# A change to a kernel

A Trainium2 kernel in Tile. Each change is traced through the code before it is run; then its result is given, and at the end why.

## The inputs

From the reference program:

~~~python
D_MODEL = 1024
BATCH = 1
SEQ = 256
DEPTH = 2
GRID_W = 64
CTX_LEN = 256
CHUNK = 64
N_MIXERS = 2
RET_HEADS = 4
RET_QK = D_MODEL
RET_V = 2 * D_MODEL
RET_DK = RET_QK // RET_HEADS
RET_DV = RET_V // RET_HEADS
RET_IN = 2 * RET_QK + 2 * RET_V
GLA_HEADS = 4
GLA_K = D_MODEL // 2
GLA_V = D_MODEL
GLA_DK = GLA_K // GLA_HEADS
GLA_DV = GLA_V // GLA_HEADS
GLA_GATE_RANK = 16
GLA_TAU = 16.0
GLA_IN = 2 * GLA_K + 2 * GLA_V + 2 * GLA_GATE_RANK
D_FF = ((8 * D_MODEL // 3 + 255) // 256) * 256
N_EXPERTS = 8
TOP_K = 2
D_FF_EXPERT = 7 * D_MODEL // 2
ROPE_BASE = 10000.0
EPS = 1e-6
N_RET = (DEPTH + 1) // 2
N_GLA = DEPTH // 2
kernel_name = 'hybrid_retention_gla_moe_prefix_dit'
_drawn_inputs = setup_inputs
def setup_inputs(seed: int = 0) -> dict:
    key = jax.random.key(seed)
    keys = iter(jax.random.split(key, 32))
    f32 = jnp.float32
    d = D_MODEL
    def nrm(shape, scale):
        return jax.random.normal(next(keys), shape, f32) * scale
    base_decay = jnp.log(-jnp.log1p(-(2.0 ** (-5.0 - jnp.arange(RET_HEADS, dtype=f32)))))
    return {
        'x': nrm((BATCH, SEQ, d), 1.0),
        'c': nrm((BATCH, d), 1.0),
        'ctx': nrm((BATCH, CTX_LEN, d), 1.0),
        'c_ctx': nrm((d,), 1.0),
        'ada_w': nrm((DEPTH, d, 6 * d), 0.5 * d ** -0.5),
        'ada_b': nrm((DEPTH, 6 * d), 0.02),
        'norm_mix_g': 1.0 + nrm((DEPTH, d), 0.02),
        'norm_ffn_g': 1.0 + nrm((DEPTH, d), 0.02),
        'final_g': 1.0 + nrm((d,), 0.02),
        'ret_w_in': nrm((N_RET, d, RET_IN), d ** -0.5),
        'ret_log_decay': base_decay[None, None, :] + nrm((N_RET, 2, RET_HEADS), 0.1),
        'ret_gn_w': 1.0 + nrm((N_RET, RET_V), 0.02),
        'ret_gn_b': nrm((N_RET, RET_V), 0.02),
        'ret_w_out': nrm((N_RET, RET_V, d), RET_V ** -0.5),
        'gla_w_in': nrm((N_GLA, d, GLA_IN), d ** -0.5),
        'gla_w_gate_up': nrm((N_GLA, 2, GLA_GATE_RANK, GLA_K), GLA_GATE_RANK ** -0.5),
        'gla_b_gate': nrm((N_GLA, 2, GLA_K), 0.1),
        'gla_norm_g': 1.0 + nrm((N_GLA, GLA_V), 0.02),
        'gla_w_out': nrm((N_GLA, GLA_V, d), GLA_V ** -0.5),
        'ffn_w_gate': nrm((N_RET, d, D_FF), d ** -0.5),
        'ffn_w_up': nrm((N_RET, d, D_FF), d ** -0.5),
        'ffn_w_down': nrm((N_RET, D_FF, d), D_FF ** -0.5),
        'moe_w_router': nrm((N_GLA, d, N_EXPERTS), d ** -0.5),
        'moe_w_gate': nrm((N_GLA, N_EXPERTS, d, D_FF_EXPERT), d ** -0.5),
        'moe_w_up': nrm((N_GLA, N_EXPERTS, d, D_FF_EXPERT), d ** -0.5),
        'moe_w_down': nrm((N_GLA, N_EXPERTS, D_FF_EXPERT, d), D_FF_EXPERT ** -0.5),
    }
def setup_inputs(seed=0):
    import zlib
    import numpy as np
    out = dict(_drawn_inputs(seed))
    spreads = {}
    factors = {'norm_mix_g': 3.826,
     'norm_ffn_g': 4.301,
     'final_g': 3.003,
     'ret_gn_w': 8.0,
     'ret_gn_b': 8.0,
     'gla_b_gate': 5.438,
     'gla_norm_g': 8.0}
    for name, (base, spread) in spreads.items():
        noise = np.random.default_rng([zlib.crc32(name.encode()), seed]).standard_normal(out[name].shape)
        drawn = base * np.exp(spread * noise) if base else spread * noise
        out[name] = jnp.asarray(drawn.astype(out[name].dtype))
    for name, factor in factors.items():
        out[name] = (out[name] * factor).astype(out[name].dtype)
    return out
~~~

## The kernel

This version passes the check below. Parts that the changes do not touch are left out, as marked.

~~~python
from contextlib import ExitStack
import concourse.bass as bass
import concourse.tile as tile
from concourse import mybir
from concourse._compat import with_exitstack
F32 = mybir.dt.float32
F32R = mybir.dt.float32r
AF = mybir.ActivationFunctionType
OP = mybir.AluOpType
P = 128
D = 1024
KT = D // P
NTOK = 512
DFF = 2816
EPS = 1e-6
STREAMS = ((0, slice(256, 512)), (1, slice(0, 256)))
@with_exitstack
def tile_hybrid(ctx: ExitStack, tc: tile.TileContext, a, out, stages=("ret", "ffn", "gla", "moe"), dbg=None):
    nc = tc.nc
    dbg = dbg or {}
    cp = ctx.enter_context(tc.tile_pool(name="cp", bufs=1))
    wp = ctx.enter_context(tc.tile_pool(name="wp", bufs=3))
    def wraw(src):
        raw = wp.tile([P, 2048], F32, tag="raw", name="raw", bufs=4)
        k = src.shape[1]
        v = raw[:, :k * src.shape[2]].rearrange("p (k n) -> p k n", k=k)
        nc.sync.dma_start(v, src)
        return v
    def wsplit(src):
        raw = wraw(src)
        k = src.shape[1]
        hi = wp.tile([P, 2048], F32R, tag="whi", name="whi")[:, :k * src.shape[2]].rearrange("p (k n) -> p k n", k=k)
        lo = wp.tile([P, 2048], F32R, tag="wlo", name="wlo")[:, :k * src.shape[2]].rearrange("p (k n) -> p k n", k=k)
        nc.scalar.copy(hi, raw)
        nc.vector.tensor_sub(lo, raw, hi.bitcast(F32))
        return hi, lo
    def rows(w, r0, nr, c0, ncol):
        return w[r0:r0 + nr, c0:c0 + ncol].rearrange("(k p) n -> p k n", p=P)
    def mm3(ps, lh, ll, rh, rl, first, last):
        nc.tensor.matmul(ps, lh, rh, start=first, stop=False)
        nc.tensor.matmul(ps, lh, rl, start=False, stop=False)
        nc.tensor.matmul(ps, ll, rh, start=False, stop=last)
    base = cp.tile([P, 258], F32, name="base")
    vec = cp.tile([P, 128], F32, name="vec")
# ... lines 45 to 53 left out
    adab = cp.tile([96, 128], F32, name="adab")
    nc.scalar.dma_start(adab, a["ada_b"].rearrange("l (r p) -> (l r) p", p=P))
    ident = base[:, 0:128]
    selb = base[:, 128:256]
    sel2 = base[:, 256:258]
    ones = cp.tile([P, P], F32, name="ones")
    nc.vector.memset(ones, 1.0 / D)
    epsc = cp.tile([P, 1], F32, name="epsc")
    nc.vector.memset(epsc, EPS)
    act = ExitStack()
    ap = act.enter_context(tc.tile_pool(name="ap", bufs=1, side="right", reuse_waits="tile"))
    xT = ap.tile([P, KT, NTOK], F32, name="xT")
    hh = ap.tile([P, KT, NTOK], F32R, name="hh")
    hl = ap.tile([P, KT, NTOK], F32R, name="hl")
    vecT = cp.tile([P, 128], F32, name="vecT")
    adabT = cp.tile([P, 96], F32, name="adabT")
    cT = cp.tile([P, KT, 32], F32, name="cT")
    nc.vector.memset(cT, 0.0)
    mods = [cp.tile([P, 48, 2], F32, name=f"mod{i}") for i in range(2)]
    tp = ctx.enter_context(tc.tile_pool(name="tp", bufs=3))
    one1 = cp.tile([1, P], F32, name="one1")
    nc.vector.memset(one1, 1.0)
    state = {}
    def new_ps(name="ps", bufs=6, tag="ps"):
        return state["pp"].tile([P, 512], F32, tag=tag, name=name, bufs=bufs)
    def gain(layer, which, base_col):
        A = cp.tile([P, KT, 2], F32, name=f"A{layer}{which}")
        g = vecT[:, base_col:base_col + 8].unsqueeze(2).to_broadcast([P, KT, 2])
        sc = mods[layer][:, which * 24 + 8:which * 24 + 16, :]
        nc.vector.scalar_tensor_tensor(A, sc, 1.0, g, OP.add, OP.mult)
        return A
    def ada_chunk(layer, c, row=None):
        ps = new_ps("psada")
        for hf in range(2):
# ... lines 88 to 91 left out
        part = tp.tile([P, 512], F32, tag="sq", name="part")
# ... lines 93 to 101 left out
    def gate_row(c):
        def row(part):
            cs = slice((c - 10) * 512, (c - 9) * 512)
            ps = new_ps("psrow")
            abrow = tp.tile([P, 512], F32, tag="sq", name="abrow")[0:1, :]
            nc.scalar.dma_start(abrow, a["ada_b"][1:2, c * 512:c * 512 + 512])
            nc.tensor.matmul(ps, selb, part, start=True, stop=False)
            nc.tensor.matmul(ps, one1, abrow, start=False, stop=True)
            nc.scalar.copy(state["g2b"][:, cs], ps)
        return row
    def rstd_from(ps, n):
        w = wp.tile([P, 2048], F32, tag="raw", name="nrm", bufs=4)
        t, r, u = (w[:, i * NTOK:i * NTOK + n] for i in range(3))
        nc.scalar.activation(t, ps, AF.Sqrt, bias=epsc)
        nc.vector.reciprocal(r, t)
        nc.vector.scalar_tensor_tensor(u, ps, EPS, r, OP.add, OP.mult)
        nc.vector.tensor_tensor(u, u, r, OP.mult)
        nc.vector.tensor_scalar(u, u, -0.5, 1.5, OP.mult, OP.add)
        nc.vector.tensor_tensor(r, r, u, OP.mult)
        return r
    def norm(layer, which, A, streams):
# ... lines 123 to 125 left out
        ps = new_ps("psms")
        for kt in range(KT):
            sq = tp.tile([P, NTOK], F32, tag="sq", name="sq")
# ... lines 129 to 131 left out
        for kt in range(KT):
            tmp = tp.tile([P, NTOK], F32, tag="sq", name="tmp")
            for s, sl in streams:
                B = mods[layer][:, which * 24 + kt, s:s + 1]
# ... lines 136 to 140 left out
    def add_gated(mt, ps, layer, which, streams, off=0):
        for s, sl in streams:
            g = mods[layer][:, which * 24 + 16 + mt, s:s + 1]
            nc.vector.scalar_tensor_tensor(xT[:, mt, sl], ps[:, sl.start - off:sl.stop - off], g, xT[:, mt, sl],
                                           OP.mult, OP.add)
    with ExitStack() as ph:
        state["pp"] = ph.enter_context(tc.tile_pool(name="pp", bufs=8, space=bass.MemoryType.PSUM))
        ctxt = wraw(a["ctx"][0].rearrange("(t p) n -> p t n", p=P))
        latt = wraw(a["x"][0].rearrange("(t p) n -> p t n", p=P))
        ps = new_ps("psv")
# ... lines 151 to 153 left out
        for kt in range(KT):
# ... lines 155 to 159 left out
        ps = new_ps("psv2")
# ... lines 161 to 166 left out
        A = gain(0, 0, 16)
        if "ret" in stages:
# ... lines 169 to 172 left out
            A = gain(0, 1, 32)
            norm(0, 1, A, STREAMS)
            ffn(tc, nc, a, locals(), new_ps, wsplit, rows, mm3, add_gated)
        if "gla" in stages:
# ... lines 177 to 181 left out
            A = gain(1, 0, 24)
# ... lines 183 to 189 left out
        if "moe" in stages:
            if "xT_in2" in dbg:
                nc.sync.dma_start(xT, dbg["xT_in2"])
            gp = ctx.enter_context(tc.tile_pool(name="g2p", bufs=1, reuse_waits="tile"))
            g2b = state["g2b"] = gp.tile([P, D], F32, name="g2b")
            for c in (10, 11):
                ada_chunk(1, c, gate_row(c))
            A = gain(1, 1, 40)
# ... lines 198 to 201 left out
def retention(tc, nc, a, env, new_ps, wsplit, wraw, rows, mm3, add_gated, ada_chunk):
    hh, hl, vecT, ident, cp, tp, epsc = (env[k] for k in ("hh", "hl", "vecT", "ident", "cp", "tp", "epsc"))
    w_in = a["ret_w_in"][0]
    w_out = a["ret_w_out"][0]
    with ExitStack() as ph:
        rp = ph.enter_context(tc.tile_pool(name="rp", bufs=1, reuse_waits="tile"))
        rope = rp.tile([P, 2, 2, 256], F32, name="rope")
        nc.scalar.dma_start(rope, a["k_rope"])
        ld = rp.tile([P, 2, 4], F32, name="ld")
        nc.scalar.dma_start(ld, a["ret_log_decay"][0].unsqueeze(0).to_broadcast([P, 2, 4]))
        lg = rp.tile([P, 2, 4], F32, name="lg")
        nc.scalar.activation(lg, ld, AF.Exp)
        nc.vector.tensor_scalar(lg, lg, -1.0, None, OP.mult)
        lg256 = rp.tile([P, 2, 4], F32, name="lg256")
        nc.vector.tensor_scalar(lg256, lg, 256.0, None, OP.mult)
        def mask(h):
            tab = wraw(a["k_ret"])
            dm = rp.tile([P, 384], F32, tag="dm", name="dm")
            cm = rp.tile([P, 384], F32, tag="cm", name="cm")
            e = [tp.tile([P, NTOK], F32, tag="sq", name=f"e{i}")[:, :384] for i in range(2)]
# ... lines 222 to 227 left out
            e = [tp.tile([P, NTOK], F32, tag="sq", name=f"x{i}")[:, :384] for i in range(2)]
            nc.scalar.activation(e[0], tab[:, 0, :], AF.Exp, scale=f, bias=lg256[:, 0, h:h + 1])
            nb = rp.tile([P, 1], F32, tag="nb", name="nb")
# ... lines 231 to 236 left out
        def qk_proj(h):
            res = []
            for which, c0 in (("q", h * 256), ("k", 3072 + h * 256)):
                wh, wl = wsplit(rows(w_in, 0, D, c0, 256))
                t = rp.tile([P, 2, NTOK], F32, tag="t" + which, name="t" + which)
                for dt in range(2):
# ... lines 243 to 247 left out
                    sw = rp.tile([P, 256], F32, tag="sw", name="sw")
# ... lines 249 to 255 left out
        def scores(qT, kT, dm, cm):
            pc = rp.tile([P, 2, NTOK], F32, tag="pc", name="pc")
            pl = rp.tile([P, 2, 256], F32, tag="pl", name="pl")
# ... lines 259 to 272 left out
        def v_proj(h):
            v = rp.tile([P, 4, 512], F32, tag="v", name="v")
# ... lines 275 to 285 left out
        def pv(pc, pl, v):
            o = rp.tile([P, 4, 512], F32, tag="o", name="o")
            for tt in range(4):
# ... lines 289 to 294 left out
                st = rp.tile([P, 6], F32, tag="st", name="st", bufs=2)
                mv = rp.tile([P, 2], F32, tag="mv", name="mv", bufs=2)
# ... lines 297 to 299 left out
                w = rp.tile([P, 4], F32, tag="w4", name="w4", bufs=2)
# ... lines 301 to 309 left out
        def g_proj(h):
            g = rp.tile([P, 4, NTOK], F32, tag="g", name="g")
            for hf in range(2):
                wh, wl = wsplit(rows(w_in, 0, D, 1024 + h * 512 + hf * 256, 256))
                for m in range(2):
                    ps = new_ps()
                    ms = slice(m * 128, m * 128 + 128)
                    for kt in range(KT):
                        mm3(ps, wh[:, kt, ms], wl[:, kt, ms], hh[:, kt, :], hl[:, kt, :], kt == 0, kt == KT - 1)
                    nc.scalar.activation(g[:, hf * 2 + m, :], ps, AF.Silu)
            return g
        def gated(h, o, g):
            oh = rp.tile([P, 4, NTOK], F32R, tag="oh", name="oh")
            ol = rp.tile([P, 4, NTOK], F32R, tag="ol", name="ol")
            for ft in range(4):
# ... lines 325 to 327 left out
                u = tp.tile([P, NTOK], F32, tag="sq", name="u")
# ... lines 329 to 334 left out
        def out_proj(h, oh, ol):
            ws = [wsplit(rows(w_out, h * 512 + hf * 256, 256, 0, D)) for hf in range(2)]
            for mt in range(KT):
                ps = new_ps()
                ms = slice(mt * 128, mt * 128 + 128)
                for ft in range(4):
                    wh, wl = ws[ft // 2]
                    mm3(ps, wh[:, ft % 2, ms], wl[:, ft % 2, ms], oh[:, ft, :], ol[:, ft, :], ft == 0, ft == 3)
                add_gated(mt, ps, 0, 0, STREAMS)
# ... lines 344 to 360 left out
def ffn(tc, nc, a, env, new_ps, wsplit, rows, mm3, add_gated):
    ada_chunk = env["ada_chunk"]
    hh, hl, tp = (env[k] for k in ("hh", "hl", "tp"))
    wg, wu, wd = (a["ffn_w_" + n][0] for n in ("gate", "up", "down"))
    with ExitStack() as ph:
        fp = ph.enter_context(tc.tile_pool(name="fp", bufs=2, reuse_waits="tile"))
        def up(c):
            gh, gl = wsplit(rows(wg, 0, D, c * 256, 256))
            uh, ul = wsplit(rows(wu, 0, D, c * 256, 256))
            ah = fp.tile([P, 2, NTOK], F32R, tag="ah", name="ah")
            al = fp.tile([P, 2, NTOK], F32R, tag="al", name="al")
            for m in range(2):
                ms = slice(m * 128, m * 128 + 128)
                pg, pu = new_ps(), new_ps()
                for ps, wh, wl in ((pg, gh, gl), (pu, uh, ul)):
                    for kt in range(KT):
                        mm3(ps, wh[:, kt, ms], wl[:, kt, ms], hh[:, kt, :], hl[:, kt, :], kt == 0, kt == KT - 1)
                t = tp.tile([P, NTOK], F32, tag="sq", name="t")
                nc.scalar.activation(t, pg, AF.Silu)
                nc.vector.tensor_tensor(t, t, pu, OP.mult)
                nc.scalar.copy(ah[:, m, :], t)
                nc.vector.tensor_sub(al[:, m, :], t, ah[:, m, :].bitcast(F32))
            return ah, al
        def down(c, ah, al):
            wh, wl = wsplit(rows(wd, c * 256, 256, 0, D))
            for mt in range(KT):
                ps = new_ps()
                ms = slice(mt * 128, mt * 128 + 128)
                for ft in range(2):
                    mm3(ps, wh[:, ft, ms], wl[:, ft, ms], ah[:, ft, :], al[:, ft, :], ft == 0, ft == 1)
                add_gated(mt, ps, 0, 1, STREAMS)
        prev = None
# ... lines 393 to 400 left out
def gla(tc, nc, a, env, new_ps, wsplit, rows, mm3, add_gated):
    hh, hl, tp, vecT, ident, epsc = (env[k] for k in ("hh", "hl", "tp", "vecT", "ident", "epsc"))
    wp = env["wp"]
    w_in, w_out = a["gla_w_in"][0], a["gla_w_out"][0]
    lat = slice(256, 512)
    H = 4
    with ExitStack() as ph:
        gp = ph.enter_context(tc.tile_pool(name="gp", bufs=1, reuse_waits="tile"))
        masks = gp.tile([P, 7, 128], mybir.dt.uint8, name="masks")
        q, kl, b, c, sf, pb = (gp.tile([P, H, 256], F32, name=n) for n in ("q", "kl", "b", "c", "sf", "pb"))
        v_tiles, r_tiles = (gp.tile([P, 4, 512], F32, name="v"), gp.tile([P, 4, 256], F32, name="r"))
        gb_stack = ExitStack()
        gb = gb_stack.enter_context(tc.tile_pool(name="gb", bufs=1, reuse_waits="tile"))
        lvl = wp.tile([P, 2048], F32, tag="raw", name="lvl", bufs=4)[:, :896]
        nc.gpsimd.dma_start(lvl, a["k_lvl"])
        nc.gpsimd.tensor_copy(masks.rearrange("p l t -> p (l t)"), lvl)
        kc = gb.tile([P, H, 256], F32, name="kc")
        L = gb.tile([P, 2, H, NTOK], F32, name="L")
        wup = gb.tile([33, 2, 512], F32, name="wup")
# ... lines 420 to 423 left out
        one = gb.tile([P, 256], F32, name="one")
        nc.gpsimd.memset(one, 1.0)
        aT = gb.tile([33, NTOK], F32, name="aT")
        nc.gpsimd.memset(aT[32:33, :], 1.0)
        wh, wl = wsplit(rows(w_in, 0, D, 3072, 32))
        ps = new_ps()
        for kt in range(KT):
            mm3(ps[0:32, :], wh[:, kt, :], wl[:, kt, :], hh[:, kt, :], hl[:, kt, :], kt == 0, kt == KT - 1)
        nc.vector.tensor_copy(aT[0:32, :], ps[0:32, :])
        def gate_z(d):
            for h in range(H):
                ps = new_ps()
                nc.tensor.matmul(ps, wup[:, d, h * 128:(h + 1) * 128], aT, start=True, stop=True)
                e = tp.tile([P, NTOK], F32, tag="sq", name="e")
                nc.scalar.activation(e, ps, AF.Abs)
                nc.scalar.activation(e, e, AF.Exp, scale=-1.0)
                nc.scalar.activation(e, e, AF.Ln, bias=1.0)
                nc.vector.scalar_tensor_tensor(L[:, d, h, :], ps, 0.0, e, OP.min, OP.subtract)
        def k_proj(p):
            wh, wl = wsplit(rows(w_in, 0, D, 1536 + p * 256, 256))
            for m in range(2):
                ps = new_ps()
                ms = slice(m * 128, m * 128 + 128)
                for kt in range(KT):
                    mm3(ps, wh[:, kt, ms], wl[:, kt, ms], hh[:, kt, :], hl[:, kt, :], kt == 0, kt == KT - 1)
                nc.scalar.copy(kc[:, 2 * p + m, :], ps[:, 0:256])
                nc.scalar.copy(kl[:, 2 * p + m, :], ps[:, lat])
        def q_proj(p):
            wh, wl = wsplit(rows(w_in, 0, D, p * 256, 256))
            ps = new_ps()
            for m in range(2):
                ms = slice(m * 128, m * 128 + 128)
                for kt in range(KT):
                    mm3(ps[:, m * 256:m * 256 + 256], wh[:, kt, ms], wl[:, kt, ms], hh[:, kt, lat], hl[:, kt, lat],
                        kt == 0, kt == KT - 1)
            nc.scalar.activation(q[:, 2 * p:2 * p + 2, :].rearrange("p h t -> p (h t)"), ps, AF.Copy, scale=128 ** -0.5)
        def expmul(x, e, m):
            nc.scalar.activation(x, e, AF.Exp, scale=1.0 / 16.0)
            nc.vector.tensor_tensor(x, x, m, OP.mult)
        def cumulate():
# ... lines 464 to 466 left out
            for h in range(H):
                f, r = L[:, 0, h, :], L[:, 1, h, :]
                scan(b[:, h, :], one, f[:, lat], 0.0, OP.mult, OP.add)
                scan(c[:, h, :][:, ::-1], one, r[:, lat][:, ::-1], 0.0, OP.mult, OP.add)
            for h in range(H):
                f, r = L[:, 0, h, :], L[:, 1, h, :]
                scan(sf[:, h, 0:255][:, ::-1], one[:, 0:255], f[:, 1:256][:, ::-1], 0.0, OP.mult, OP.add)
                scan(pb[:, h, 1:256], one[:, 0:255], r[:, 0:255], 0.0, OP.mult, OP.add)
            for t in (sf, pb):
                expmul(t, t, kc)
        def scores(p):
            hs = slice(2 * p, 2 * p + 2)
            qp, kp, bp, cp_ = q[:, hs, :], kl[:, hs, :], b[:, hs, :], c[:, hs, :]
            pd = gc.tile([P, 2, 2, 128], F32, tag="pd", name="pd")
            po = gc.tile([P, 2, 2, 128], F32, tag="po", name="po")
            pc = gc.tile([P, 2, 2, 256], F32, tag="pc", name="pc")
            ps = new_ps()
            psv = ps.rearrange("p (h j t) -> p h j t", h=2, j=2)
            for h in range(2):
                for jt in range(2):
                    js = slice(jt * 128, jt * 128 + 128)
                    nc.tensor.matmul(psv[:, h, jt, :], kp[:, h, js], qp[:, h, js], start=True, stop=True)
            nc.scalar.activation(pd.rearrange("p h j t -> p (h j t)"), ps, AF.Copy, scale=2.0)
            for lv, s in enumerate((128, 64, 32, 16, 8, 4, 2, 1)):
                dq = gc.tile([P, 2, 256], F32, tag="dq", name="dq", bufs=2)
                dk = gc.tile([P, 2, 256], F32, tag="dk", name="dk", bufs=2)
                def blk(t):
                    return t.rearrange("p h (n u s) -> p (h n) u s", u=2, s=s)
                B, C, Q, K = blk(bp), blk(cp_), blk(dq), blk(dk)
                n = 256 // s
# ... lines 497 to 506 left out
                for h in range(2):
                    for jt in range(2):
                        it = 1 - jt if s == 128 else jt
                        nc.tensor.matmul(psv[:, h, jt, :], dk[:, h, jt * 128:jt * 128 + 128],
                                         dq[:, h, it * 128:it * 128 + 128], start=True, stop=True)
                if s == 128:
                    nc.scalar.copy(po.rearrange("p h j t -> p (h j t)"), ps)
                else:
                    nc.vector.copy_predicated(pd.rearrange("p h j t -> p (h j) t"),
                                              masks[:, lv - 1, :].unsqueeze(1).to_broadcast([P, 4, 128]),
# ... lines 517 to 519 left out
            for h in range(2):
                ps = new_ps()
                for jt in range(2):
                    js = slice(jt * 128, jt * 128 + 128)
                    o = ps[:, jt * 256:jt * 256 + 256]
                    nc.tensor.matmul(o, sf[:, 2 * p + h, js], bp[:, h, :], start=True, stop=False)
                    nc.tensor.matmul(o, pb[:, 2 * p + h, js], cp_[:, h, :], start=False, stop=True)
                nc.scalar.copy(pc[:, h, :, :].rearrange("p j t -> p (j t)"), ps)
            return pd, po, pc
        def v_proj(p):
            v = v_tiles
            pss = [new_ps() for _ in range(4)]
            for hf in range(2):
                wh, wl = wsplit(rows(w_in, hf * 512, 512, 2048 + p * 512, 512))
                for k in range(4):
                    kt = hf * 4 + k
                    for tt in range(4):
                        ts = slice(tt * 128, tt * 128 + 128)
                        mm3(pss[tt], hh[:, kt, ts], hl[:, kt, ts], wh[:, k, :], wl[:, k, :], kt == 0, kt == KT - 1)
            for tt in range(4):
                nc.scalar.copy(v[:, tt, :], pss[tt])
            return v
        def r_proj(p):
            r = r_tiles
            for hf in range(2):
                wh, wl = wsplit(rows(w_in, 0, D, 512 + p * 512 + hf * 256, 256))
                ps = new_ps()
                for m in range(2):
                    ms = slice(m * 128, m * 128 + 128)
                    for kt in range(KT):
                        mm3(ps[:, m * 256:m * 256 + 256], wh[:, kt, ms], wl[:, kt, ms], hh[:, kt, lat], hl[:, kt, lat],
                            kt == 0, kt == KT - 1)
                nc.scalar.activation(r[:, 2 * hf:2 * hf + 2, :].rearrange("p m t -> p (m t)"), ps, AF.Silu)
            return r
        def pv(pd, po, pc, v):
            o = gc.tile([P, 2, 2, 256], F32, tag="o", name="o")
            ss = gc.tile([P, 4], F32, tag="ss", name="ss")
            for it in range(2):
                ps = new_ps()
                ts = slice(it * 128, it * 128 + 128)
                for h in range(2):
                    src = [(pc[:, h, jt, ts], jt) for jt in range(2)]
                    src += [((pd if jt == it else po)[:, h, jt, :], 2 + jt) for jt in range(2)]
                    for n, (l, j) in enumerate(src):
                        nc.tensor.matmul(ps[:, h * 256:h * 256 + 256], l, v[:, j, h * 256:h * 256 + 256],
                                         start=n == 0, stop=n == 3)
                for h in range(2):
                    nc.scalar.copy(o[:, it, h, :], ps[:, h * 256:h * 256 + 256])
                    sq = tp.tile([P, NTOK], F32, tag="sq", name="sq")
                    nc.scalar.activation(sq[:, :256], ps[:, h * 256:h * 256 + 256], AF.Square,
                                         accum_out=ss[:, it * 2 + h:it * 2 + h + 1])
            t = gc.tile([P, 4], F32, tag="t4", name="t")
            r = gc.tile([P, 4], F32, tag="r4", name="r")
            u = gc.tile([P, 4], F32, tag="u4", name="u")
            nc.vector.tensor_scalar(ss, ss, 1.0 / 256.0, EPS, OP.mult, OP.add)
            nc.scalar.activation(t, ss, AF.Sqrt)
            nc.vector.reciprocal(r, t)
            nc.vector.tensor_tensor(u, ss, r, OP.mult)
            nc.vector.tensor_tensor(u, u, r, OP.mult)
            nc.vector.tensor_scalar(u, u, -0.5, 1.5, OP.mult, OP.add)
            nc.vector.tensor_tensor(r, r, u, OP.mult)
            ov = o.rearrange("p i h t -> p (i h) t")
            nc.vector.tensor_tensor(ov, ov, r.unsqueeze(2).to_broadcast([P, 4, 256]), OP.mult)
            return o
        def out_proj(p, o, r):
            oh = gc.tile([P, 4, 256], F32R, tag="oh", name="oh")
            ol = gc.tile([P, 4, 256], F32R, tag="ol", name="ol")
            for h in range(2):
                ps = new_ps()
                u = tp.tile([P, NTOK], F32, tag="sq", name="u")
                for m in range(2):
                    for it in range(2):
                        nc.tensor.transpose(ps[:, m * 256 + it * 128:m * 256 + it * 128 + 128],
                                            o[:, it, h, m * 128:m * 128 + 128], ident)
                    ft = 2 * h + m
                    i = 80 + 4 * p + ft
                    nc.vector.scalar_tensor_tensor(u[:, m * 256:m * 256 + 256], ps[:, m * 256:m * 256 + 256],
                                                   vecT[:, i:i + 1], r[:, ft, :], OP.mult, OP.mult)
                uv = u.rearrange("p (m t) -> p m t", m=2)
                nc.scalar.copy(oh[:, 2 * h:2 * h + 2, :], uv)
                nc.vector.tensor_sub(ol[:, 2 * h:2 * h + 2, :], uv, oh[:, 2 * h:2 * h + 2, :].bitcast(F32))
            ws = [wsplit(rows(w_out, p * 512 + hf * 256, 256, 0, D)) for hf in range(2)]
            for mt in range(KT):
                ps = new_ps()
                ms = slice(mt * 128, mt * 128 + 128)
                for ft in range(4):
                    wh, wl = ws[ft // 2]
# ... lines 607 to 616 left out
        gc = ph.enter_context(tc.tile_pool(name="gc", bufs=1, reuse_waits="tile"))
# ... lines 618 to 623 left out
def moe(tc, nc, a, out, env, new_ps, wsplit, rows, mm3):
    hh, hl, xT, tp, cp, ident, epsc, g2b = (env[k] for k in ("hh", "hl", "xT", "tp", "cp", "ident", "epsc", "g2b"))
    E, FE, FC = 8, 3584, 512
    NC = FE // FC
    lat = slice(256, 512)
    wr, wg, wu, wd = (a["moe_w_" + n][0] for n in ("router", "gate", "up", "down"))
    def sel(w, e):
        return w[e] if isinstance(e, int) else w[bass.ds(e, 1), :, :].rearrange("e k n -> (e k) n")
    with ExitStack() as ph:
        mp = ph.enter_context(tc.tile_pool(name="mp", bufs=1, reuse_waits="tile"))
        km = mp.tile([P, 320], F32, name="km")
        nc.scalar.dma_start(km, a["k_moe"])
        upper, iota, tri = km[:, 0:128], km[:, 128:256], km[:, 256:320].rearrange("p (e f) -> p e f", e=E)
        one = mp.tile([P, P], F32, name="one")
        nc.vector.memset(one, 1.0)
        fg = mp.tile([P, D], F32, name="fg")
        nc.scalar.dma_start(fg, a["final_g"].unsqueeze(0).to_broadcast([P, D]))
        wrt = mp.tile([P, KT, E], F32, name="wrt")
        nc.scalar.dma_start(wrt, wr.rearrange("(k p) e -> p k e", p=P))
        wrh = mp.tile([P, KT, E], F32R, name="wrh")
        wrl = mp.tile([P, KT, E], F32R, name="wrl")
        nc.scalar.copy(wrh, wrt)
        nc.vector.tensor_sub(wrl, wrt, wrh.bitcast(F32))
        ps = new_ps()
        for kt in range(KT):
            mm3(ps[0:E, 0:256], wrh[:, kt, :], wrl[:, kt, :], hh[:, kt, lat], hl[:, kt, lat], kt == 0, kt == KT - 1)
        lgT = mp.tile([E, 256], F32, name="lgT")
        nc.vector.tensor_copy(lgT, ps[0:E, 0:256])
        lg = mp.tile([P, 2, E], F32, name="lg")
        ps = new_ps()
        for tt in range(2):
            nc.tensor.transpose(ps[:, tt * E:tt * E + E], lgT[:, tt * 128:tt * 128 + 128], ident[:E, :E])
        nc.vector.tensor_copy(lg.rearrange("p t e -> p (t e)"), ps[:, 0:2 * E])
        gt = mp.tile([P, 2, E, E], F32, name="gt")
        eq = mp.tile([P, 2, E, E], F32, name="eq")
        selm = mp.tile([P, 2, E], F32, name="selm")
        gate = mp.tile([P, 2, E], F32, name="gate")
        mx = mp.tile([P, 2], F32, name="mx")
        for tt in range(2):
            other = lg[:, tt, :].unsqueeze(1).to_broadcast([P, E, E])
            mine = lg[:, tt, :].unsqueeze(2).to_broadcast([P, E, E])
            nc.vector.tensor_tensor(gt[:, tt], other, mine, OP.is_gt)
            nc.vector.tensor_tensor(eq[:, tt], other, mine, OP.is_equal)
            nc.vector.tensor_tensor(eq[:, tt], eq[:, tt], tri, OP.mult)
        nc.vector.tensor_tensor(gt, gt, eq, OP.add)
        nc.vector.tensor_reduce(selm, gt, mybir.AxisListType.X, OP.add)
        nc.vector.tensor_scalar(selm, selm, 1.5, None, OP.is_lt)
        nc.vector.tensor_reduce(mx, lg, mybir.AxisListType.X, OP.max)
        nc.vector.tensor_tensor(gate, lg, mx.unsqueeze(2).to_broadcast([P, 2, E]), OP.subtract)
        nc.scalar.activation(gate, gate, AF.Exp)
        nc.vector.tensor_tensor(gate, gate, selm, OP.mult)
        nc.vector.tensor_reduce(mx, gate, mybir.AxisListType.X, OP.add)
        nc.vector.reciprocal(mx, mx)
        nc.vector.tensor_tensor(gate, gate, mx.unsqueeze(2).to_broadcast([P, 2, E]), OP.mult)
        pos = mp.tile([P, 2, E], F32, name="pos")
        ps = new_ps()
        nc.tensor.matmul(ps[:, 0:8], upper, selm[:, 0, :], start=True, stop=True)
        nc.tensor.matmul(ps[:, 8:16], one, selm[:, 0, :], start=True, stop=False)
        nc.tensor.matmul(ps[:, 8:16], upper, selm[:, 1, :], start=False, stop=True)
        nc.tensor.matmul(ps[:, 16:24], one, selm[:, 0, :], start=True, stop=False)
        nc.tensor.matmul(ps[:, 16:24], one, selm[:, 1, :], start=False, stop=True)
        pv = pos.rearrange("p t e -> p (t e)")
        nc.vector.scalar_tensor_tensor(pv, ps[:, 0:16], 1.0, selm.rearrange("p t e -> p (t e)"), OP.add, OP.mult)
        nc.vector.tensor_scalar(pv, pv, -1.0, None, OP.add)
        cmax = mp.tile([1, 1], F32, name="cmax")
        cint = mp.tile([1, 1], mybir.dt.int32, name="cint")
        nc.vector.tensor_reduce(cmax, ps[0:1, 16:24], mybir.AxisListType.X, OP.max)
        nc.vector.tensor_copy(cint, cmax)
        xl = mp.tile([P, 2, D], F32, name="xl")
        th = mp.tile([P, 2, D], F32R, name="th")
        tl = mp.tile([P, 2, D], F32R, name="tl")
        for src, dst in ((hh, th), (hl, tl), (xT, xl)):
            for tt in range(2):
                for q in range(2):
                    ps = new_ps()
                    for k in range(4):
                        s = src[:, q * 4 + k, 256 + tt * 128:384 + tt * 128]
                        nc.tensor.transpose(ps[:, k * 128:k * 128 + 128], s if src is xT else s.bitcast(F32), ident)
                    nc.any.tensor_copy(dst[:, tt, q * 512:q * 512 + 512], ps)
        env["act"].close()
        xp = ph.enter_context(tc.tile_pool(name="xp", bufs=2, reuse_waits="tile"))
        def gather(p_col, g_col, n):
            G = xp.tile([P, 2, n, P], F32R, tag="G", name="G")
            GT = xp.tile([P, n, 2, P], F32R, tag="GT", name="GT")
            gs = xp.tile([P, n], F32, tag="gs", name="gs")
            xh = xp.tile([P, KT, n, P], F32R, tag="xh", name="xh")
            xw = xp.tile([P, KT, n, P], F32R, tag="xw", name="xw")
            for tt in range(2):
                for e in range(n):
                    nc.vector.tensor_scalar(G[:, tt, e, :], iota, p_col(tt, e), None, OP.is_equal)
            ps = new_ps()
            for e in range(n):
                for tt in range(2):
                    nc.tensor.matmul(ps[:, e:e + 1], G[:, tt, e, :].bitcast(F32), g_col(tt, e), start=tt == 0, stop=tt == 1)
            nc.vector.tensor_copy(gs, ps[:, 0:n])
            ps = new_ps()
            for e in range(n):
                for tt in range(2):
                    c = (e * 2 + tt) * 128
                    nc.tensor.transpose(ps[:, c:c + 128], G[:, tt, e, :].bitcast(F32), ident)
            nc.vector.tensor_copy(GT.rearrange("p e t s -> p (e t s)"), ps[:, 0:n * 256])
            for kt in range(KT):
                ps = new_ps()
                ks = slice(kt * 128, kt * 128 + 128)
                w = n * 128
                for o, src in ((0, th), (w, tl)):
                    for tt in range(2):
                        nc.tensor.matmul(ps[:, o:o + w], src[:, tt, ks], G[:, tt].rearrange("p e s -> p (e s)"),
                                         start=tt == 0, stop=tt == 1)
                nc.scalar.copy(xh[:, kt].rearrange("p e s -> p (e s)"), ps[:, 0:w])
                nc.vector.tensor_copy(xw[:, kt].rearrange("p e s -> p (e s)"), ps[:, w:2 * w])
            return [(xh[:, :, e, :], xw[:, :, e, :], gs[:, e:e + 1], GT[:, e]) for e in range(n)]
        def up(e, c, xh, xw):
            pg, pu = new_ps(), new_ps()
            for w, ps in ((wg, pg), (wu, pu)):
                for hf in range(2):
                    wh, wl = wsplit(rows(sel(w, e), hf * 512, 512, c * FC, FC))
                    for k in range(4):
                        kt = hf * 4 + k
                        mm3(ps, xh[:, kt, :], xw[:, kt, :], wh[:, k, :], wl[:, k, :], kt == 0, kt == KT - 1)
            t = tp.tile([P, NTOK], F32, tag="sq", name="t")
            nc.scalar.activation(t, pg, AF.Silu)
            nc.vector.tensor_tensor(t, t, pu, OP.mult)
            return t
        def down(e, c, t, y):
            ps = new_ps()
            for k in range(4):
                nc.tensor.transpose(ps[:, k * 128:k * 128 + 128], t[:, k * 128:k * 128 + 128], ident)
            ah = xp.tile([P, 4, P], F32R, tag="ah", name="ah")
            al = xp.tile([P, 4, P], F32R, tag="al", name="al")
            pv = ps.rearrange("p (k s) -> p k s", k=4)
            nc.scalar.copy(ah, pv)
            nc.vector.tensor_sub(al, pv, ah.bitcast(F32))
            for hf in range(2):
                wh, wl = wsplit(rows(sel(wd, e), c * FC + hf * 256, 256, 0, D))
                for k in range(2):
                    ft = hf * 2 + k
                    for nh in range(2):
                        ns = slice(nh * 512, nh * 512 + 512)
                        mm3(y[nh], ah[:, ft, :], al[:, ft, :], wh[:, k, ns], wl[:, k, ns],
                            c == 0 and ft == 0, c == NC - 1 and ft == 3)
        def scatter(y, gs, GT):
            yh = xp.tile([P, D], F32R, tag="yh", name="yh", bufs=1)
            yl = xp.tile([P, D], F32R, tag="yl", name="yl", bufs=1)
            for nh in range(2):
                ns = slice(nh * 512, nh * 512 + 512)
                t = tp.tile([P, NTOK], F32, tag="sq", name="t")
                nc.vector.scalar_tensor_tensor(t, y[nh], gs, g2b[:, ns], OP.mult, OP.mult)
                nc.scalar.copy(yh[:, ns], t)
                nc.vector.tensor_sub(yl[:, ns], t, yh[:, ns].bitcast(F32))
            for tt in range(2):
                for nh in range(2):
                    ns = slice(nh * 512, nh * 512 + 512)
                    ps = new_ps()
                    nc.tensor.matmul(ps, GT[:, tt, :], yh[:, ns], start=True, stop=False)
                    nc.tensor.matmul(ps, GT[:, tt, :], yl[:, ns], start=False, stop=True)
                    nc.vector.tensor_tensor(xl[:, tt, ns], xl[:, tt, ns], ps, OP.add)
        def new_y():
            return [new_ps("y", 2, "y") for _ in range(2)]
        ex = []
        prev = None
        for e in range(E):
            if e % 2 == 0:
                ex += gather(lambda tt, i: pos[:, tt, e + i:e + i + 1], lambda tt, i: gate[:, tt, e + i:e + i + 1], 2)
            y = None
            for c in range(NC):
                t = up(e, c, ex[e][0], ex[e][1])
                if prev is not None:
                    pe, pc, pt, py = prev
                    if pc == 0:
                        py = new_y()
                    down(pe, pc, pt, py)
                    if pc == NC - 1:
                        scatter(py, ex[pe][2], ex[pe][3])
                    y = py if pe == e else None
                prev = (e, c, t, y)
        down(E - 1, NC - 1, prev[2], prev[3])
        scatter(prev[3], ex[E - 1][2], ex[E - 1][3])
        many = nc.values_load(cint[0:1, 0:1], min_val=0, max_val=256)
        with tc.If(many > 128):
            nc.vector.tensor_scalar(pos, pos, -128.0, None, OP.add)
            with tc.For_i(0, E, 1) as e:
                x, xlo, gs, GT = gather(lambda tt, i: pos[:, tt, 0:1], lambda tt, i: gate[:, tt, 0:1], 1)[0]
                y = new_y()
                for c in range(NC):
                    down(e, c, up(e, c, x, xlo), y)
                scatter(y, gs, GT)
                for t in (pos, gate):
                    r = mp.tile([P, 2, E], F32, tag="rot", name="rot")
                    nc.vector.tensor_copy(r[:, :, 0:E - 1], t[:, :, 1:E])
                    nc.vector.tensor_copy(r[:, :, E - 1:E], t[:, :, 0:1])
                    nc.vector.tensor_copy(t, r)
        ss = mp.tile([P, 2], F32, name="ss")
        w = mp.tile([P, 3, 2], F32, name="w")
        for tt in range(2):
            sq = xp.tile([P, D], F32, tag="fin", name="sq")
            nc.scalar.activation(sq, xl[:, tt, :], AF.Square, accum_out=ss[:, tt:tt + 1])
        t, r, u = (w[:, i, :] for i in range(3))
        nc.vector.tensor_scalar(ss, ss, 1.0 / D, EPS, OP.mult, OP.add)
        nc.scalar.activation(t, ss, AF.Sqrt)
        nc.vector.reciprocal(r, t)
        nc.vector.tensor_tensor(u, ss, r, OP.mult)
        nc.vector.tensor_tensor(u, u, r, OP.mult)
        nc.vector.tensor_scalar(u, u, -0.5, 1.5, OP.mult, OP.add)
        nc.vector.tensor_tensor(r, r, u, OP.mult)
        for tt in range(2):
            o = xp.tile([P, D], F32, tag="fin", name="o")
            nc.vector.scalar_tensor_tensor(o, xl[:, tt, :], r[:, tt:tt + 1], fg, OP.mult, OP.mult)
            nc.sync.dma_start(out[0, tt * 128:tt * 128 + 128, :], o)
_INS = ['x', 'c', 'ctx', 'c_ctx', 'ada_w', 'ada_b', 'norm_mix_g', 'norm_ffn_g', 'final_g',
# ... lines 834 to 837 left out
def constants():
# ... lines 839 to 842 left out
    for g in range(4):
        base[32 * g, 128:256] = 1.0
        for s in range(2):
            base[32 * g + s, 256 + s] = 1.0
    pos = np.arange(256)
    p = np.arange(P)
    freq = (f(10000.0) ** (-(np.arange(64, dtype=f)) / f(64))).astype(f)
    rope = np.zeros((P, 2, 2, 256), f)
    for dt, t in enumerate((pos // 64, pos % 64)):
        ang = (t.astype(f)[None, :] * freq[p % 64][:, None]).astype(f)
        rope[:, 0, dt] = np.cos(ang)
        rope[:, 1, dt] = np.sin(ang) * np.where(p < 64, -1.0, 1.0)[:, None]
    rel = (np.arange(384) - 128)[None, :] - p[:, None]
    tab = np.zeros((P, 5, 384), f)
    tab[:, 0] = rel
# ... lines 858 to 862 left out
    km[:, 0:128] = np.triu(np.ones((P, P)), 1)
    km[:, 128:256] = np.arange(P)[None, :]
    km[:, 256:320] = (np.arange(8)[None, :] < np.arange(8)[:, None]).reshape(64)
    j, i = np.arange(P)[:, None], np.arange(P)[None, :]
    lvl = np.zeros((P, 7, 128), f)
    for n, w in enumerate((64, 32, 16, 8, 4, 2, 1)):
        lvl[:, n] = (j // (2 * w) == i // (2 * w)) & (j // w != i // w)
    return {"k_moe": km, "k_lvl": lvl.reshape(P, 896), "k_base": base, "k_rope": rope, "k_ret": tab}
def kernel(**inputs):
    import numpy as np
    import concourse.bacc as bacc
    from concourse.bass_utils import run_bass_kernel_spmd
    nc = bacc.Bacc("TRN2", target_bir_lowering=False, num_devices=1)
    arrays, args = {}, {}
    for name, v in {**{n: inputs[n] for n in _INS}, **constants()}.items():
        v = np.ascontiguousarray(v)
        arrays[f"in_{name}_dram"] = v
        args[name] = nc.dram_tensor(f"in_{name}_dram", v.shape, mybir.dt.from_np(v.dtype), kind="ExternalInput").ap()
    o = nc.dram_tensor("out_0_dram", (1, 256, 1024), F32, kind="ExternalOutput").ap()
    with tile.TileContext(nc) as tc:
        tile_hybrid(tc, args, o)
    r = run_bass_kernel_spmd(nc, [arrays], core_ids=[0])
    return r.results[0]["out_0_dram"]
~~~

## The check

Each version is built for the chip and then run in the instruction-level simulator with its race detector on. The run must end, and the outputs must be finite and agree with the reference within bounds. A version can fail by a data race, a semaphore race, a deadlock, NaN or inf, wrong values, a read of memory that it has not written, or a refusal by the build. The simulator fills memory that was never written with NaN and refuses most reads of bytes that still belong to an earlier tile. Tile gives a tile its slot at its first write; tiles of one tag take their slots in the order in which the code first writes them, while other ready work may be reordered; a deadlock over slots is found when the kernel is built.

## Change 1, to the kernel above

~~~diff
--- before.py
+++ after.py
@@ -708,44 +708,54 @@
             gs = xp.tile([P, n], F32, tag="gs", name="gs")
             xh = xp.tile([P, KT, n, P], F32R, tag="xh", name="xh")
             xw = xp.tile([P, KT, n, P], F32R, tag="xw", name="xw")
-            for tt in range(2):
+            w = n * 128
+            def onehot():
+                for tt in range(2):
+                    for e in range(n):
+                        nc.vector.tensor_scalar(G[:, tt, e, :], iota, p_col(tt, e), None, OP.is_equal)
+            def turned():
+                ps = new_ps()
                 for e in range(n):
-                    nc.vector.tensor_scalar(G[:, tt, e, :], iota, p_col(tt, e), None, OP.is_equal)
-            ps = new_ps()
-            for e in range(n):
-                for tt in range(2):
-                    nc.tensor.matmul(ps[:, e:e + 1], G[:, tt, e, :].bitcast(F32), g_col(tt, e), start=tt == 0, stop=tt == 1)
-            nc.vector.tensor_copy(gs, ps[:, 0:n])
-            ps = new_ps()
-            for e in range(n):
-                for tt in range(2):
-                    c = (e * 2 + tt) * 128
-                    nc.tensor.transpose(ps[:, c:c + 128], G[:, tt, e, :].bitcast(F32), ident)
-            nc.vector.tensor_copy(GT.rearrange("p e t s -> p (e t s)"), ps[:, 0:n * 256])
-            for kt in range(KT):
+                    for tt in range(2):
+                        nc.tensor.matmul(ps[:, e:e + 1], G[:, tt, e, :].bitcast(F32), g_col(tt, e),
+                                         start=tt == 0, stop=tt == 1)
+                nc.vector.tensor_copy(gs, ps[:, 0:n])
+                ps = new_ps()
+                for e in range(n):
+                    for tt in range(2):
+                        c = (e * 2 + tt) * 128
+                        nc.tensor.transpose(ps[:, c:c + 128], G[:, tt, e, :].bitcast(F32), ident)
+                nc.scalar.copy(GT.rearrange("p e t s -> p (e t s)"), ps[:, 0:n * 256])
+            def piece(kt):
                 ps = new_ps()
                 ks = slice(kt * 128, kt * 128 + 128)
-                w = n * 128
                 for o, src in ((0, th), (w, tl)):
                     for tt in range(2):
                         nc.tensor.matmul(ps[:, o:o + w], src[:, tt, ks], G[:, tt].rearrange("p e s -> p (e s)"),
                                          start=tt == 0, stop=tt == 1)
                 nc.scalar.copy(xh[:, kt].rearrange("p e s -> p (e s)"), ps[:, 0:w])
-                nc.vector.tensor_copy(xw[:, kt].rearrange("p e s -> p (e s)"), ps[:, w:2 * w])
-            return [(xh[:, :, e, :], xw[:, :, e, :], gs[:, e:e + 1], GT[:, e]) for e in range(n)]
-        def up(e, c, xh, xw):
-            pg, pu = new_ps(), new_ps()
-            for w, ps in ((wg, pg), (wu, pu)):
+                nc.scalar.copy(xw[:, kt].rearrange("p e s -> p (e s)"), ps[:, w:2 * w])
+            pieces = [onehot, turned] + [lambda kt=kt: piece(kt) for kt in range(KT)]
+            return pieces, [(xh[:, :, e, :], xw[:, :, e, :], gs[:, e:e + 1], GT[:, e]) for e in range(n)]
+        def up(e, c, xh, xw, mid=()):
+            pss = []
+            for w in (wg, wu):
+                ps = new_ps()
                 for hf in range(2):
                     wh, wl = wsplit(rows(sel(w, e), hf * 512, 512, c * FC, FC))
                     for k in range(4):
                         kt = hf * 4 + k
                         mm3(ps, xh[:, kt, :], xw[:, kt, :], wh[:, k, :], wl[:, k, :], kt == 0, kt == KT - 1)
-            t = tp.tile([P, NTOK], F32, tag="sq", name="t")
-            nc.scalar.activation(t, pg, AF.Silu)
-            nc.vector.tensor_tensor(t, t, pu, OP.mult)
+                    if mid and w is wg and hf == 0:
+                        mid[0]()
+                pss.append(ps)
+                t = tp.tile([P, NTOK], F32, tag="sq", name="t") if w is wg else t
+                if w is wg:
+                    nc.scalar.activation(t, ps, AF.Silu)
+                else:
+                    nc.vector.tensor_tensor(t, t, ps, OP.mult)
             return t
-        def down(e, c, t, y):
+        def turn(t):
             ps = new_ps()
             for k in range(4):
                 nc.tensor.transpose(ps[:, k * 128:k * 128 + 128], t[:, k * 128:k * 128 + 128], ident)
@@ -754,6 +764,8 @@
             pv = ps.rearrange("p (k s) -> p k s", k=4)
             nc.scalar.copy(ah, pv)
             nc.vector.tensor_sub(al, pv, ah.bitcast(F32))
+            return ah, al
+        def down(e, c, ah, al, y):
             for hf in range(2):
                 wh, wl = wsplit(rows(sel(wd, e), c * FC + hf * 256, 256, 0, D))
                 for k in range(2):
@@ -762,7 +774,7 @@
                         ns = slice(nh * 512, nh * 512 + 512)
                         mm3(y[nh], ah[:, ft, :], al[:, ft, :], wh[:, k, ns], wl[:, k, ns],
                             c == 0 and ft == 0, c == NC - 1 and ft == 3)
-        def scatter(y, gs, GT):
+        def scale(y, gs):
             yh = xp.tile([P, D], F32R, tag="yh", name="yh", bufs=1)
             yl = xp.tile([P, D], F32R, tag="yl", name="yl", bufs=1)
             for nh in range(2):
@@ -771,43 +783,64 @@
                 nc.vector.scalar_tensor_tensor(t, y[nh], gs, g2b[:, ns], OP.mult, OP.mult)
                 nc.scalar.copy(yh[:, ns], t)
                 nc.vector.tensor_sub(yl[:, ns], t, yh[:, ns].bitcast(F32))
-            for tt in range(2):
-                for nh in range(2):
-                    ns = slice(nh * 512, nh * 512 + 512)
-                    ps = new_ps()
-                    nc.tensor.matmul(ps, GT[:, tt, :], yh[:, ns], start=True, stop=False)
-                    nc.tensor.matmul(ps, GT[:, tt, :], yl[:, ns], start=False, stop=True)
-                    nc.vector.tensor_tensor(xl[:, tt, ns], xl[:, tt, ns], ps, OP.add)
+            return yh, yl
+        def scatter(GT, ys, tt, nh):
+            ns = slice(nh * 512, nh * 512 + 512)
+            ps = new_ps()
+            nc.tensor.matmul(ps, GT[:, tt, :], ys[0][:, ns], start=True, stop=False)
+            nc.tensor.matmul(ps, GT[:, tt, :], ys[1][:, ns], start=False, stop=True)
+            nc.vector.tensor_tensor(xl[:, tt, ns], xl[:, tt, ns], ps, OP.add)
         def new_y():
             return [new_ps("y", 2, "y") for _ in range(2)]
-        ex = []
-        prev = None
-        for e in range(E):
-            if e % 2 == 0:
-                ex += gather(lambda tt, i: pos[:, tt, e + i:e + i + 1], lambda tt, i: gate[:, tt, e + i:e + i + 1], 2)
-            y = None
-            for c in range(NC):
+        ex = {}
+        todo = []
+        def scattered(e, y):
+            ys = scale(y, ex[e][2])
+            return [lambda tt=tt, nh=nh: scatter(ex[e][3], ys, tt, nh) for tt in range(2) for nh in range(2)]
+        def gathered(e):
+            pieces, res = gather(lambda tt, i: pos[:, tt, e + i:e + i + 1], lambda tt, i: gate[:, tt, e + i:e + i + 1], 2)
+            for i in range(2):
+                ex[e + i] = res[i]
+            return pieces
+        for p in gathered(0):
+            p()
+        items = [(e, c) for e in range(E) for c in range(NC)]
+        prev, y = None, None
+        for e, c in items:
+            if e % 2 == 1 and c == 1 and e + 1 < E:
+                todo += gathered(e + 1)
+            if prev is None:
                 t = up(e, c, ex[e][0], ex[e][1])
-                if prev is not None:
-                    pe, pc, pt, py = prev
-                    if pc == 0:
-                        py = new_y()
-                    down(pe, pc, pt, py)
-                    if pc == NC - 1:
-                        scatter(py, ex[pe][2], ex[pe][3])
-                    y = py if pe == e else None
-                prev = (e, c, t, y)
-        down(E - 1, NC - 1, prev[2], prev[3])
-        scatter(prev[3], ex[E - 1][2], ex[E - 1][3])
+            else:
+                pe, pc, pt = prev
+                box = []
+                t = up(e, c, ex[e][0], ex[e][1], [lambda: box.extend(turn(pt))])
+                for _ in range(2):
+                    if todo:
+                        todo.pop(0)()
+                if pc == 0:
+                    y = new_y()
+                down(pe, pc, *box, y)
+                if pc == NC - 1:
+                    todo = scattered(pe, y) + todo
+            prev = (e, c, t)
+        down(E - 1, NC - 1, *turn(prev[2]), y)
+        for p in todo + scattered(E - 1, y):
+            p()
         many = nc.values_load(cint[0:1, 0:1], min_val=0, max_val=256)
         with tc.If(many > 128):
             nc.vector.tensor_scalar(pos, pos, -128.0, None, OP.add)
             with tc.For_i(0, E, 1) as e:
-                x, xlo, gs, GT = gather(lambda tt, i: pos[:, tt, 0:1], lambda tt, i: gate[:, tt, 0:1], 1)[0]
+                pieces, res = gather(lambda tt, i: pos[:, tt, 0:1], lambda tt, i: gate[:, tt, 0:1], 1)
+                for p in pieces:
+                    p()
+                x, xlo, gs, GT = res[0]
                 y = new_y()
                 for c in range(NC):
-                    down(e, c, up(e, c, x, xlo), y)
-                scatter(y, gs, GT)
+                    down(e, c, *turn(up(e, c, x, xlo)), y)
+                ys = scale(y, gs)
+                for i in range(4):
+                    scatter(GT, ys, i // 2, i % 2)
                 for t in (pos, gate):
                     r = mp.tile([P, 2, E], F32, tag="rot", name="rot")
                     nc.vector.tensor_copy(r[:, :, 0:E - 1], t[:, :, 1:E])
~~~

### Trace

1. The diff, in its order.
   - `gather` now makes tiles `G`, `GT`, `gs`, `xh`, `xw` (pool `xp`, two slots per tag) and returns ten closures: `onehot`, `turned`, and `piece(kt)` for kt 0..7. The copies to `GT` and `xw` move from vector to scalar.
   - `up` allocates one `ps` per weight, takes an optional `mid`, and creates `t` (tag `sq`) after the `wg` sums.
   - `turn` is split out of `down` (tags `ah`, `al`, one `ps`).
   - `scatter` is split into `scale` (tags `yh`, `yl`, bufs=1) and a four-way `scatter`.
   - The expert loop becomes 56 items with a queue `todo`, of which at most two entries are run per item.
   - The `If`/`For_i` branch runs the pieces at once.

2. Operands of the moved copies. `nc.scalar.copy(GT..., ps[...])` and `nc.scalar.copy(xw..., ps[...])` read PSUM and write SBUF. The Trainium skill's PSUM page lets ScalarE read PSUM at any element-aligned address. `xh` was already written by that engine in the same form, so both new operands are legal.

3. Do the closures bind the right values? In `gathered(e)` the column lambdas capture that call's own parameter `e`. `scattered(e, y)` likewise captures its own `e` and `ys`. `lambda kt=kt: piece(kt)` fixes kt, and `lambda tt=tt, nh=nh` fixes both indices. The `mid` lambda reads `box` and `pt`, but `up` calls it in the same item. No late binding goes wrong.

4. `up`'s local names. `t = tp.tile(...) if w is wg else t` is bound on the first pass, since the tuple is `(wg, wu)`. `mid[0]()` runs once, after the first four k-tiles of `wg`. `turn` opens its own bank while one accumulation sits in another `ps`; with six `ps` slots plus two `y` slots the eight banks suffice. Two live `ps` tiles never share a bank, so the `start` flags stay apart.

5. `y` slots. `new_y` runs at items with `pc == 0`, that is (e,1). The previous pair's last reader is `scale`, called directly inside `scattered` at the end of (e,0). Hence both `y` slots have all their readers written before the next pair's first write, and no slot cycle appears here.

6. `yh`/`yl`, one slot each. `scale` for expert 0 is written at the end of (1,0), and its four scatters sit at the front of `todo`, so they run at (1,1) and (1,2). The next `scale` comes at (2,0). Readers precede the rewrite in code order. At the tail, expert 6's scatters run at (7,1) and (7,2), so `todo` is empty when `scattered(7, y)` calls `scale`.

7. Does `todo` finish a gather before `up` needs it? `NC = 3584 / 512 = 7`, so c runs 0..6.
   - First gather: `for p in gathered(0): p()` runs all ten pieces before item (0,0). Experts 0 and 1 are complete.
   - Item (1,0): prev is (0,6). `todo` is empty at the two pops. After `down(0, 6, ...)`, `todo = scattered(pe, y) + todo` leaves 4 entries.
   - Item (1,1): `if e % 2 == 1 and c == 1 and e + 1 < E` adds ten entries for experts 2 and 3, so 14. Two pops leave 12.
   - (1,2) leaves 10: the scatters are gone.
   - (1,3) runs `onehot` and `turned`, leaving 8.
   - (1,4) runs pieces 0 and 1; (1,5) pieces 2 and 3; (1,6) pieces 4 and 5. Two entries are left: pieces 6 and 7.

8. Item (2,0) follows. The line `t = up(e, c, ex[e][0], ex[e][1], [lambda: box.extend(turn(pt))])` stands before `for _ in range(2): if todo: todo.pop(0)()`. Inside `up`, hf=1 and k=2,3 give kt=6 and 7, and `mm3(ps, xh[:, kt, :], xw[:, kt, :], ...)` reads `xh[:, 6]`, `xh[:, 7]`, `xw[:, 6]`, `xw[:, 7]`. Pieces 6 and 7, the only writers of those slices, are issued only after this `up`.

9. Could something drain the two entries earlier? The `mid` hook runs only `turn(pt)`. The condition `c == 1` adds the gather no earlier, and no pop outside the loop exists before the tail. Could the scatters be absent? Expert 0's `pc == NC - 1` is met at (1,0) without condition, so the four entries always precede the ten. Six items times two pops is 12 against 14 queued.

10. Could Tile order the read after the later write? Dependencies follow the written order: a read traced before a write becomes write-after-read, so the pieces wait on `up`, not the reverse. The matmuls find no writer of those slices of this tile.

11. What lies in those bytes? Experts 2 and 3 take the second slot of `xh` and `xw`, first written by piece 0 at (1,4). The slice kt=6..7 of `xh` is 2 × 2 × 128 × 4 = 2048 bytes per partition, with as much in `xw`. Pair 0 sits in the first slot, so the second slot has never held an `xh` in this pool. The bytes are either never written or left over from an earlier pool's tile in the same region, such as one of the retention, ffn or gla phases. The exact placement does not follow from the printed lines, but both cases are a read before the write. If it were merely never written, NaN would spread through `pg` only if that read is let through.

12. Later trips. Items (3,1) and (5,1) repeat the count: 4 + 10 queued, 12 popped, so experts 4 and 6 meet it again, with old slot contents of pair 0 or pair 1 underneath. The first meeting is at (2,0).

13. Slots for the second reuse. Gather(4) first writes at (3,3). The last readers of pair 0 are the scatters of expert 1 at (2,1) and (2,2), written earlier, so no deadlock arises there. `ah`/`al` are made and consumed within one item with two slots. `sq`, with three slots, holds at most the previous `t`, the new `t` and one `scale` temporary in turn.

14. The `For_i` branch runs all pieces before `up`, in the old order, with `y` fresh each trip; nothing is left queued there.

15. Weighing. Operands, closures, banks and slot rings close. The queue arithmetic does not: `up(2, 0, ...)` certainly reads `xh` and `xw` at kt=6,7 before pieces 6 and 7 are written, on every schedule. The likely first report is a read of unwritten or stale bytes; NaN would be the form seen only if that read is let through, and wrong finite values are less likely still. The forecast is failure by that read.

Verdict before the run: it reads memory that it has not written, or goes out of bounds (chance of passing: 3 in 100).

### Result

The version read memory that it had not written, or went out of bounds.

~~~text
RuntimeError: Attempt to read data for sbuf tensor xh_8575 (id: 889) accessed memory that's potentially conflicting with
  - oh_7120 (line 585, id: 661)
~~~

## Trying a fix

Steps 7 and 8 found this fault: `xh_8575` (id 889) is read at unwritten slices, whose bytes still belong to `oh_7120` (id 661), which line 585 makes in `gla`, as step 11 allowed. A repair must run all fourteen entries before the next pair's first `up`.

~~~diff
--- before.py
+++ after.py
@@ -808,5 +808,5 @@
         prev, y = None, None
         for e, c in items:
-            if e % 2 == 1 and c == 1 and e + 1 < E:
+            if e % 2 == 1 and c == 0 and e + 1 < E:
                 todo += gathered(e + 1)
             if prev is None:
~~~

Queued at (1,0), `onehot` and `turned` run there; four scatters then go in front of eight pieces, and six items pop those twelve, ending with pieces 6 and 7 at (1,6). The count is exact, without slack. Gather(4) now first writes at (3,0), still after pair 0's last scatter at (2,2), and `yh`/`yl` keep their order. A fault hidden behind the first read is the main remaining risk. Chance of passing: 90 in 100.

The patched version passed the check.

The run confirms that queueing the pieces at `(1,0)` ends the refused read; the patched version was not run on a chip. The patch cures the fault and keeps the queue, though without slack: seven items pop exactly fourteen entries. "must run all fourteen entries" is too strong: `onehot` and the eight `piece(kt)` entries are what the next `up` needs. Three pops in `for _ in range(2)` would be another place to mend.

## Why change 1 failed

The deciding rule is that a producer must be written before its reader. A read that is written first has no dependency on a later write, so Tile has nothing to hold it back with. The earlier kernel ran the whole `gather` before `up`.

The fault would give wrong values on a chip too: the matmuls would multiply leftover bytes as activations.

The trace in hindsight. Steps 7 and 8 decided it, and both hold. In step 11 the name `pg` belongs to the earlier kernel; the changed `up` calls that bank `ps`. The result settles that step's doubt: the bytes still belonged to a tile of an earlier phase. The repeats at `(3,1)` and `(5,1)` in step 12 follow from the code, but the failing run stopped before showing them; in the patched version the gathers are queued at `(3,0)` and `(5,0)`, and the queue is empty before the next pair's first `up`. No deciding step rested on left-out lines.

To carry over. When a producer is cut into queued pieces drained at a fixed rate per item, count the entries, including those put at the front, against the pops before the first consumer is written.
